# A change to a kernel

A Trainium2 kernel in Tile for eight cores. Each change is traced through the code before it is run; then its result is given, and at the end why.

## The inputs

From the reference program:

~~~python
D_MODEL = 1024
BATCH = 1
SEQ = 512
DEPTH = 2
GRID_W = 64
CTX_LEN = 256
EPS = 1e-6
N_MOD = 9
D_FF = 2816
D_CONV = 512
CONV_W = 3
MLA_HEADS = 8
MLA_NOPE = 64
MLA_ROPE = 32
MLA_V = 64
MLA_Q_RANK = 256
MLA_KV_RANK = 128
MLA_SCALE = (MLA_NOPE + MLA_ROPE) ** -0.5
ROPE_BASE = 10000.0
Q_BLOCK = 128
EVEN_Q_START = 3 * D_CONV
EVEN_KV_START = EVEN_Q_START + MLA_Q_RANK
D_EVEN_IN = EVEN_KV_START + MLA_KV_RANK + MLA_ROPE
D_EVEN_OUT = D_CONV + MLA_HEADS * MLA_V
HGRN_HEADS = 8
HGRN_EXPAND = 128
D_HGRN = HGRN_HEADS * HGRN_EXPAND
HGRN_SCALE = HGRN_EXPAND ** -0.5
HGRN_CHUNK = 64
D_ODD_IN = 5 * D_HGRN
N_EVEN = (DEPTH + 1) // 2
N_ODD = DEPTH // 2
kernel_name = "hybrid_conv_mla_hgrn2_macaron_dit"
_drawn_inputs = setup_float32
def setup_float32(seed: int = 0) -> dict:
    key = jax.random.key(0)
    ks = jax.random.split(key, 22)
    def nrm(k, shape, scale=1.0):
        return jax.random.normal(k, shape, jnp.float32) * scale
    def w(k, shape, fan_in, scale=1.0):
        return nrm(k, shape, scale * fan_in ** -0.5)
    def gain(k, shape):
        return 1.0 + nrm(k, shape, 0.02)
    return {
        "x": nrm(ks[0], (BATCH, SEQ, D_MODEL)),
        "c": nrm(ks[1], (BATCH, D_MODEL)),
        "ctx": nrm(ks[2], (BATCH, CTX_LEN, D_MODEL)),
        "c_ctx": nrm(ks[3], (D_MODEL,)),
        "ada_w": w(ks[4], (DEPTH, D_MODEL, N_MOD * D_MODEL), D_MODEL, 0.5),
        "ada_b": nrm(ks[5], (DEPTH, N_MOD * D_MODEL), 0.02),
        "norm_g": gain(ks[6], (DEPTH, 3, D_MODEL)),
        "ffn_w1": w(ks[7], (DEPTH, 2, D_MODEL, D_FF), D_MODEL),
        "ffn_w3": w(ks[8], (DEPTH, 2, D_MODEL, D_FF), D_MODEL),
        "ffn_w2": w(ks[9], (DEPTH, 2, D_FF, D_MODEL), D_FF),
        "even_w_in": w(ks[10], (N_EVEN, D_MODEL, D_EVEN_IN), D_MODEL),
        "even_conv_w": w(ks[11], (N_EVEN, CONV_W, D_CONV), CONV_W),
        "mla_q_norm_g": gain(ks[12], (N_EVEN, MLA_Q_RANK)),
        "mla_w_uq": w(ks[13], (N_EVEN, MLA_Q_RANK, MLA_HEADS * (MLA_NOPE + MLA_ROPE)), MLA_Q_RANK),
        "mla_kv_norm_g": gain(ks[14], (N_EVEN, MLA_KV_RANK)),
        "mla_w_ukv": w(ks[15], (N_EVEN, MLA_KV_RANK, MLA_HEADS * (MLA_NOPE + MLA_V)), MLA_KV_RANK),
        "even_w_out": w(ks[16], (N_EVEN, D_EVEN_OUT, D_MODEL), D_EVEN_OUT),
        "odd_w_in": w(ks[17], (N_ODD, D_MODEL, D_ODD_IN), D_MODEL),
        "hgrn_lb_logits": nrm(ks[18], (DEPTH, 2, D_HGRN), 0.1),
        "hgrn_g_norm_g": gain(ks[19], (N_ODD, HGRN_EXPAND)),
        "odd_w_out": w(ks[20], (N_ODD, D_HGRN, D_MODEL), D_HGRN),
        "final_norm_g": gain(ks[21], (D_MODEL,)),
    }
def setup_float32(seed=0):
    import zlib
    import numpy as np
    out = dict(_drawn_inputs(seed))
    spreads = {}
    factors = {'ctx': 4.694,
     'norm_g': 3.933,
     'mla_q_norm_g': 23.147,
     'mla_kv_norm_g': 24.458,
     'hgrn_lb_logits': 3.88,
     'hgrn_g_norm_g': 54.945,
     'final_norm_g': 7.603}
    for name, (base, spread) in spreads.items():
        noise = np.random.default_rng([zlib.crc32(name.encode()), seed]).standard_normal(out[name].shape)
        drawn = base * np.exp(spread * noise) if base else spread * noise
        out[name] = __import__('jax').numpy.asarray(drawn.astype(out[name].dtype))
    for name, factor in factors.items():
        out[name] = (out[name] * factor).astype(out[name].dtype)
    return out
def setup_inputs():
    return {k: jnp.asarray(v).astype(jnp.bfloat16) for k, v in setup_float32(0).items()}
~~~

## The kernel

This version passes the check below. Parts that the changes do not touch are left out, as marked.

~~~python
import numpy as np
import ml_dtypes
import concourse.bass as bass
from concourse import mybir
dt = mybir.dt
ALU = mybir.AluOpType
AF = mybir.ActivationFunctionType
AX = mybir.AxisListType
F32, F16, BF, FR, I32 = dt.float32, dt.float16, dt.bfloat16, dt.float32r, dt.int32
GROUPS = [list(range(8))]
EPS = 1e-6
MLA_SCALE = 96 ** -0.5
HG_SCALE = 128 ** -0.5
def input_shard_spec():
    C = ("core_a", "core_b", "hbm")
    return {
        "ffn_w1": (None, None, None, C),
        "ffn_w3": (None, None, None, C),
        "ffn_w2": (None, None, C, None),
        "even_conv_w": (None, None, C),
        "mla_w_uq": (None, None, C),
        "mla_w_ukv": (None, None, C),
        "odd_w_out": (None, C, None),
        "hgrn_lb_logits": (None, None, C),
    }
def _rope():
    inv = (10000.0 ** (-np.arange(8, dtype=np.float32) / 8)).astype(np.float32)
    tok = np.arange(512)
    ang = np.stack([(tok // 64)[:, None] * inv, (tok % 64)[:, None] * inv], 1).astype(np.float32)
    c = np.repeat(np.cos(ang)[:, :, None, :], 2, 2).reshape(512, 32)
    s = np.repeat(np.sin(ang)[:, :, None, :], 2, 2).reshape(512, 32)
    q = np.zeros((64, 768), np.float32)
    q[0:32, 0:512] = c.T
    q[32:64, 0:512] = s.T
    q[0:32, 512:] = 1.0
    return q
def _masks():
    s = np.arange(128)[:, None]
    t = np.arange(128)[None]
    same = (s // 64) == (t // 64)
    return np.stack([same & (s <= t), same & (s >= t)], 1).astype(np.uint16)
def kernel(tc, ins, outs):
    nc = tc.nc
    V, A, T, SP = nc.vector, nc.scalar, nc.tensor, nc.sync
    pid = SP.partition_id()
# ... lines 46 to 48 left out
    idh_d = nc.inline_tensor(eye.astype(np.float16), name="idh_d")
    idb_d = nc.inline_tensor(eye.astype(ml_dtypes.bfloat16), name="idb_d")
    CH = 100000
    with tc.sbuf_pool(name="cst", bufs=1) as C, tc.sbuf_pool(name="wt", bufs=1) as W, \
            tc.sbuf_pool(name="act", bufs=1) as P, tc.sbuf_pool(name="wk", bufs=2) as K, \
            tc.psum_pool(name="pm", bufs=1) as PM:
        def ps_mm(tag="mm"):
            return PM.tile([128, 512], F32, name=tag, tag=tag, bufs=2 if tag == "mm" else 3)
        def ps_st(shape, d=F32):
            return PM.tile(shape, d, name="st", tag="st", bufs=3)
        def ps_ys():
            return PM.tile([128, 8, 32], F32, name="ys", tag="st", bufs=3)
        def mx(shape, d=F32):
            return PM.tile(shape, d, name="mx", tag="mx", bufs=3)
        last = [None]
        def mm(*a, **k):
            last[0] = T.matmul(*a, **k)
            return last[0]
        def dep(later, earlier):
            tc.add_manual_dep(later.ins, earlier.ins.name,
                              mybir.DependencyInfo(mybir.DependencyClass.Sync, mybir.DependencyReason.DATA), reason="pace")
        def ld(out, in_):
            d = SP.dma_start(out=out, in_=in_)
            if last[0] is not None:
                dep(d, last[0])
            return d
        Q = []
        def tick(n=1):
            for _ in range(n):
                if Q:
                    Q.pop(0)()
        def gather(dst, src, pat, stream, kind="repeat"):
            with tc.collective(replica_groups=GROUPS, shared_outs=[dst], sems=1, stream=stream) as cc:
                inc = cc.remote_dma_broadcast_einops(dst, src, remote_sem=cc.sems[0], **{kind: pat})
                cc.wait_inc(cc.sems[0], inc, acquire=[dst])
        cc_ = C.tile([128, 2, 8], BF, name="cc_")
        A.dma_start(out=cc_[:, 0, :], in_=ins["c"][0, :].rearrange("(p k) -> p k", k=8))
        A.dma_start(out=cc_[:, 1, :], in_=ins["c_ctx"].rearrange("(p k) -> p k", k=8))
        idb = C.tile([128, 128], BF, name="idb")
        A.dma_start(out=idb[:], in_=idb_d[:, :])
        ada0a = W.tile([128, 8, 256], BF, name="ada0a")
        SP.dma_start(out=ada0a[:], in_=ins["ada_w"][0, :, bass.ds(pid * 256, 256)].rearrange("(p k) n -> p k n", k=8))
        xrow = P.tile([96, 1024], BF, name="xrow", tag="xrow")
        SP.dma_start(out=xrow[64:96], in_=ins["ctx"][0, bass.ds(pid * 32, 32), :])
        for g in range(2):
            SP.dma_start(out=xrow[g * 32:(g + 1) * 32], in_=ins["x"][0, bass.ds(pid * 32 + g * 256, 32), :])
        rows = C.tile([128, 128], BF, name="rows")
        V.memset(rows[:], 0.0)
        A.dma_start(out=rows[0:48], in_=ins["norm_g"].rearrange("l j (k p) -> (l j k) p", p=128))
        A.dma_start(out=rows[48:56], in_=ins["final_norm_g"].rearrange("(k p) -> k p", p=128))
        A.dma_start(out=rows[56:58], in_=ins["mla_q_norm_g"].rearrange("o (k p) -> (o k) p", p=128))
        A.dma_start(out=rows[58:59], in_=ins["mla_kv_norm_g"][:, :])
        A.dma_start(out=rows[59:60], in_=ins["hgrn_g_norm_g"][:, :])
        SP.dma_start(out=rows[60:62], in_=ins["ada_b"][0, bass.ds(pid * 256, 256)].rearrange("(m p) -> m p", p=128))
        SP.dma_start(out=rows[62:69], in_=ins["ada_b"][0, bass.ds(pid * 896 + 2048, 896)].rearrange("(m p) -> m p", p=128))
        SP.dma_start(out=rows[69:78], in_=ins["ada_b"][1, bass.ds(pid * 1152, 1152)].rearrange("(m p) -> m p", p=128))
        A.dma_start(out=rows[78:82], in_=ins["hgrn_lb_logits"].rearrange("l d p -> (l d) p"))
        A.dma_start(out=rows[82:85, 0:64], in_=ins["even_conv_w"][0])
        idh = C.tile([128, 128], F16, name="idh")
        A.dma_start(out=idh[:], in_=idh_d[:, :])
        qtab = C.tile([128, 768], F32, name="qtab")
        mask = C.tile([128, 2, 2, 128], dt.uint16, name="mask")
        w13, w2 = {}, {}
        def ffn_pieces(l, j):
            w13[l, j] = W.tile([128, 2, 8, 352], BF, name=f"w13_{l}{j}", tag="w13", bufs=2)
            w2[l, j] = W.tile([128, 3, 1024], BF, name=f"w2_{l}{j}", tag="w2", bufs=2)
            a, b = w13[l, j], w2[l, j]
            f2 = ins["ffn_w2"][l, j]
            return [lambda: ld(a[:, 0], ins["ffn_w1"][l, j].rearrange("(k p) f -> p k f", p=128)),
                    lambda: ld(a[:, 1], ins["ffn_w3"][l, j].rearrange("(k p) f -> p k f", p=128)),
                    lambda: (ld(b[:, 0:2], f2[0:256].rearrange("(k p) f -> p k f", p=128)),
                             ld(b[0:96, 2], f2[256:352]))]
        ffn_tiles = {}
        f00 = ffn_pieces(0, 0)
        f00[0]()
        f00[1]()
        adab = W.tile([128, 8, 896], BF, name="ada0b", tag="ada")
        ewin = ins["even_w_in"][0]
        win0 = W.tile([128, 8, 672], BF, name="win0", tag="win")
        wc, wcv = win0[:, :, 0:416], win0[:, :, 416:672]
        wuq = W.tile([128, 2, 96], BF, name="wuq")
        wukv = W.tile([128, 128], BF, name="wukv")
        wo = [W.tile([128, 1024], BF, name=f"wo{l}") for l in range(2)]
        ada1 = {}
        wod = {}
        def ada0b_piece(i):
            ld(adab[:, 2 * i:2 * i + 2], ins["ada_w"][0].rearrange("(p k) n -> p k n", k=8)[:, 2 * i:2 * i + 2, bass.ds(pid * 896 + 2048, 896)])
        def ada1_piece(i):
            if not ada1:
                ada1[0] = W.tile([128, 8, 1152], BF, name="ada1", tag="ada")
            ld(ada1[0][:, 2 * i:2 * i + 2], ins["ada_w"][1].rearrange("(p k) n -> p k n", k=8)[:, 2 * i:2 * i + 2, bass.ds(pid * 1152, 1152)])
        def conv_piece(i, o):
            ld(wcv[:, :, i * 64:(i + 1) * 64], ewin[:, bass.ds(pid * 64 + o, 64)].rearrange("(k p) f -> p k f", p=128))
        def small_piece():
            ld(wuq[:], ins["mla_w_uq"][0].rearrange("(k p) f -> p k f", p=128))
            ld(wukv[:], ins["mla_w_ukv"][0])
            ld(qtab[64:128], qtab_d[:, :])
            for h in range(2):
                ld(wo[0][h * 64:(h + 1) * 64], ins["even_w_out"][0, bass.ds(pid * 64 + h * 512, 64), :])
        def wod_piece(i):
            if not wod:
                wod[0] = W.tile([128, 8, 5, 128], BF, name="wod", tag="win")
            ld(wod[0][:, :, i, :], ins["odd_w_in"][0][:, bass.ds(pid * 128 + i * 1024, 128)].rearrange("(k p) f -> p k f", p=128))
        def small2_piece():
            for j in range(2):
                ld(mask[:, :, j, :], mask_d[:, :, :])
            ld(wo[1][:], ins["odd_w_out"][0])
        ones = {}
        for n in (1024, 256, 128):
            ones[n] = C.tile([128, 128], FR, name=f"ones{n}")
            V.memset(ones[n][:].bitcast(F32), 1.0 / n)
        one1 = C.tile([1, 128], FR, name="one1")
        V.memset(one1[:].bitcast(F32), 1.0)
        epsr = C.tile([1, 256], FR, name="epsr")
        V.memset(epsr[:].bitcast(F32), EPS)
        cs = C.tile([128, 2, 8], F32, name="cs")
        A.activation(cs[:], cc_[:], AF.Tanh, scale=0.5)
        V.scalar_tensor_tensor(cs[:], cs[:], 1.0, cc_[:], ALU.add, ALU.mult)
        V.tensor_scalar(cs[:], cs[:], 0.5, None, ALU.mult)
        sc = C.tile([128, 8, 4], F16, name="sc")
        V.tensor_copy(sc[:, :, 0:2], cs[:].rearrange("p v k -> p k v"))
        V.tensor_tensor(sc[:, :, 2:4], cs[:].rearrange("p v k -> p k v"), sc[:, :, 0:2], ALU.subtract)
        X = [P.tile([128, 8, 32], F32, name=f"X{g}") for g in range(3)]
        xps = mx([128, 8, 96], BF)
        for k in range(8):
            T.transpose(xps[:, k, :], xrow[:, k * 128:(k + 1) * 128], idb[0:96, 0:96])
        for g in (2, 0, 1):
            V.tensor_copy(X[g][:], xps[:, :, g * 32:(g + 1) * 32])
        vps = ps_st([128, 128], BF)
        T.transpose(vps[:], rows[:], idb[:])
        vec = C.tile([128, 128], F32, name="vec")
        V.tensor_copy(vec[:], vps[:])
        ng = vec[:, 0:48].rearrange("p (l j k) -> p l j k", l=2, j=3)
        MOD = {}
        for l in range(2):
            MOD[l] = [C.tile([128, 3, 2, 8], F32, name=f"{n}{l}") for n in ("am", "bm", "gm")]
        def ada_mods(l, m0, n, wt, brow):
            ps = ps_st([128, n, 4])
            for m in range(n):
                for k in range(8):
                    mm(ps[:, m, :], lhsT=wt[:, k, m * 128:(m + 1) * 128], rhs=sc[:, k, :], start=k == 0, stop=k == 7)
            lo = C.tile([128, n, 2], F32, name=f"alo{l}{m0}")
            A.copy(lo[:], ps[:, :, 2:4])
            V.tensor_tensor(lo[:], lo[:], vec[:, brow:brow + n].unsqueeze(2).to_broadcast([128, n, 2]), ALU.add)
            snd = C.tile([128, n, 2], F32, name=f"asnd{l}{m0}")
            V.tensor_tensor(snd[:], ps[:, :, 0:2], lo[:], ALU.add)
            allm = C.tile([128, 8, 2 * n], F32, name=f"mods{l}{m0}")
            gather(allm[:], snd[:].rearrange("p m v -> p (m v)"), "R p f -> S p R f", "m")
            mv = allm[:].rearrange("p r (i v) -> p (r i) v", v=2).rearrange("p (m k) v -> p m v k", k=8)
            am, bm, gm = MOD[l]
            def sel(c):
                js = [j for j in range(3) if m0 <= 3 * j + c < m0 + n]
                if not js:
                    return None, None
                f = 3 * js[0] + c - m0
                return slice(js[0], js[-1] + 1), mv[:, f:f + 3 * len(js) - 2:3]
            j, s = sel(1)
            for v in range(2):
                V.scalar_tensor_tensor(am[:, j, v], s[:, :, v], 1.0, ng[:, l, j, :], ALU.add, ALU.mult)
            j, s = sel(0)
            for v in range(2):
                V.tensor_copy(bm[:, j, v], s[:, :, v])
            j, s = sel(2)
            if s is not None:
                for v in range(2):
                    V.tensor_scalar(gm[:, 0:3:2, v], s[:, 0:3:2, v], 0.5, None, ALU.mult)
                V.tensor_copy(gm[:, 1], s[:, 1])
        def rsqrt(ms, n):
            y = K.tile([128, 64], F32, name="ry")
            V.tensor_scalar(y[:, 0:n].bitcast(I32), ms.bitcast(I32), -0.5, float(0x5F3759DF), ALU.mult, ALU.add)
            t = K.tile([128, 64], F32, name="rt")
            for _ in range(2):
                V.tensor_tensor(t[:, 0:n], y[:, 0:n], y[:, 0:n], ALU.mult)
                V.scalar_tensor_tensor(t[:, 0:n], t[:, 0:n], -0.5, ms, ALU.mult, ALU.mult)
                V.scalar_tensor_tensor(y[:, 0:n], t[:, 0:n], 1.5, y[:, 0:n], ALU.add, ALU.mult)
            return y
        def b_t(ap, n=32):
            return ap.unsqueeze(2).to_broadcast([128, 8, n])
        def rms(g, gain, out, bias=None):
            sq = K.tile([128, 8, 32], FR, name="sq")
            A.activation(sq[:], X[g][:], AF.Square)
            xa = K.tile([128, 8, 32], F32, name="xa")
            V.tensor_tensor(xa[:], X[g][:], b_t(gain), ALU.mult)
            st = ps_st([128, 32])
            for k in range(8):
                mm(st[:], lhsT=ones[1024][:], rhs=sq[:, k, :], start=k == 0, stop=False)
            mm(st[:], lhsT=one1[:], rhs=epsr[:, 0:32], start=False, stop=True)
            rs = rsqrt(st[:], 32)
            rb = rs[:, 0:32].unsqueeze(1).to_broadcast([128, 8, 32])
            if bias is None:
                V.tensor_tensor(out, xa[:], rb, ALU.mult)
            else:
                V.tensor_tensor(xa[:], xa[:], rb, ALU.mult)
                V.tensor_tensor(out, xa[:], b_t(bias), ALU.add)
        UO = [P.tile([128, 8, 32], F16, name=f"UO{g}") for g in range(3)]
        UA = [P.tile([128, 8, 8, 32], F16, name=f"UA{g}") for g in range(3)]
        RCV = [P.tile([128, 8, 256], F16, name=f"RCV{g}") for g in range(3)]
        PART = [P.tile([128, 8, 8, 32], F16, name=f"PART{g}") for g in range(3)]
        def norm_gather(g, l, j):
            with tc.high_priority(offset=CH):
                am, bm, _ = MOD[l]
                v = 1 if g == 2 else 0
                rms(g, am[:, j, v, :], UO[g][:], bm[:, j, v, :])
                gather(UA[g][:].rearrange("p r k t -> p r (k t)"), UO[g][:].rearrange("p k t -> p (k t)"),
                       "R p f -> S p R f", f"g{g}")
        def scatter(g, terms, tag):
            n = len(terms)
            for d2 in range(4):
                pt = ps_mm(tag)
                for jj in range(2):
                    d = 2 * d2 + jj
                    for m, (lh, rh) in enumerate(terms):
                        mm(pt[:, jj * 256:(jj + 1) * 256], lhsT=lh[:, d * 128:(d + 1) * 128], rhs=rh, start=m == 0, stop=m == n - 1)
                o = PART[g][:, :, 2 * d2:2 * d2 + 2, :].rearrange("p s k t -> p k s t")
                i = pt[:].rearrange("p (k s t) -> p k s t", k=2, s=8)
                if d2 % 2 == 0:
                    A.copy(o, i)
                else:
                    V.tensor_copy(o, i)
                tick()
            gather(RCV[g][:], PART[g][:].rearrange("p s k t -> p s (k t)"), "R p S f -> S p R f", f"g{g}", "rearrange")
        def fin(g, l, j):
            with tc.high_priority(offset=CH):
                ys = ps_ys()
                for r in range(8):
                    mm(ys[:].rearrange("p k t -> p (k t)"), lhsT=idh[:], rhs=RCV[g][:, r, :], start=r == 0, stop=r == 7)
                t = K.tile([128, 8, 32], F32, name="nt")
                V.tensor_tensor(t[:], ys[:], b_t(MOD[l][2][:, j, 1 if g == 2 else 0, :]), ALU.mult)
                V.tensor_tensor(X[g][:], X[g][:], t[:], ALU.add)
        def gemm(g, l, j, tag="mm", tanh=False, first=None):
            w_a, w_b = w13[l, j], w2[l, j]
            h = K.tile([128, 3, 256], F16, name="h" + tag)
            for m in range(3):
                M = 128 if m < 2 else 96
                pt = ps_mm(tag)
                for w in range(2):
                    for k in range(8):
                        mm(pt[0:M, w * 256:(w + 1) * 256], lhsT=w_a[:, w, k, m * 128:m * 128 + M],
                           rhs=UA[g][:, :, k, :], start=k == 0, stop=k == 7)
                        if first and m == w == k == 0:
                            first()
                s = K.tile([128, 256], F32, name="s" + tag)
                if tanh:
                    A.activation(s[0:M], pt[0:M, 0:256], AF.Tanh, scale=0.5)
                    V.scalar_tensor_tensor(s[0:M], s[0:M], 1.0, pt[0:M, 0:256], ALU.add, ALU.mult)
                    V.scalar_tensor_tensor(h[0:M, m, :], s[0:M], 0.5, pt[0:M, 256:512], ALU.mult, ALU.mult)
                else:
                    A.activation(s[0:M], pt[0:M, 0:256], AF.Silu)
                    V.tensor_tensor(h[0:M, m, :], s[0:M], pt[0:M, 256:512], ALU.mult)
                tick()
            scatter(g, [(w_b[0:(128, 128, 96)[m], m], h[0:(128, 128, 96)[m], m, :]) for m in range(3)], tag)
        wq = W.tile([128, 2, 128], FR, name="wq")
        wkv = W.tile([128, 128], FR, name="wkv")
        def mix0_weights():
            V.tensor_copy(wcv[:, :, 192:224], wc[:, :, 384:416])
            for i in range(2):
                V.tensor_scalar(wq[:, i, 0:96], wuq[:, i], vec[:, 56 + i:57 + i], None, ALU.mult)
            for a in range(2):
                o = 16 * a
                V.tensor_scalar(wcv[:, :, 224 + o:232 + o], wc[:, :, 392 + o:400 + o], -1.0, None, ALU.mult)
                V.tensor_copy(wcv[:, :, 232 + o:240 + o], wc[:, :, 384 + o:392 + o])
                V.tensor_scalar(wq[:, :, 96 + o:104 + o], wq[:, :, 72 + o:80 + o], -1.0, None, ALU.mult)
                V.tensor_copy(wq[:, :, 104 + o:112 + o], wq[:, :, 64 + o:72 + o])
            V.tensor_scalar(wkv[:], wukv[:], vec[:, 58:59], None, ALU.mult)
        CA = [P.tile([128, 8, 96], FR, name=f"CA{g}", tag=f"CA{g}") for g in range(3)]
        KT = P.tile([128, 768], FR, name="KT", tag="KT")
        QT = [P.tile([96, 256], FR, name=f"QT{g}") for g in range(3)]
        VV = P.tile([128, 6, 64], F16, name="VV")
        AB = [P.tile([128, 256], F16, name=f"AB{g}") for g in range(3)]
        gv = P.tile([64, 514 + 258], F32, name="gv", tag="gv")
        gb = P.tile([64, 768], F32, name="gb", tag="gb")
        for o in (0, 513, 514, 771):
            V.memset(gv[:, o:o + 1], 0.0)
        def latents(g):
            with tc.high_priority(offset=CH):
                cps = ps_st([128, 3, 32])
                for i in range(3):
                    for k in range(8):
                        mm(cps[:, i, :], lhsT=wc[:, k, i * 128:(i + 1) * 128], rhs=UO[g][:, k, :], start=k == 0, stop=k == 7)
                csq = K.tile([128, 3, 32], FR, name="csq")
                A.activation(csq[:], cps[:], AF.Square)
                cst = ps_st([128, 2, 32])
                for k in range(2):
                    mm(cst[:, 0, :], lhsT=ones[256][:], rhs=csq[:, k, :], start=k == 0, stop=False)
                mm(cst[:, 0, :], lhsT=one1[:], rhs=epsr[:, 0:32], start=False, stop=True)
                mm(cst[:, 1, :], lhsT=ones[128][:], rhs=csq[:, 2, :], start=True, stop=False)
                mm(cst[:, 1, :], lhsT=one1[:], rhs=epsr[:, 0:32], start=False, stop=True)
                rs = rsqrt(cst[:].rearrange("p a b -> p (a b)"), 64)
                csend = K.tile([128, 3, 32], FR, name="csend")
                V.tensor_tensor(csend[:, 0:2], cps[:, 0:2], rs[:, 0:32].unsqueeze(1).to_broadcast([128, 2, 32]), ALU.mult)
                V.tensor_tensor(csend[:, 2], cps[:, 2], rs[:, 32:64], ALU.mult)
                gather(CA[g][:], csend[:].rearrange("p i t -> p (i t)"), "R p f -> S p R f", f"c{g}")
        def conv_in(g):
            with tc.high_priority(offset=CH):
                s_ = slice(g * 256, (g + 1) * 256)
                p2 = mx([128, 512])
                for k in range(8):
                    mm(p2[:, 0:256], lhsT=wcv[:, k, 128:256], rhs=UA[g][:, :, k, :], start=k == 0, stop=k == 7)
                for k in range(8):
                    mm(p2[:, 256:512], lhsT=wcv[:, k, 0:128], rhs=UA[g][:, :, k, :], start=k == 0, stop=k == 7)
                kr = K.tile([128, 2, 256], F32, name="rope", tag="rope")
                V.tensor_tensor(kr[64:96, 0], p2[64:96, 0:256], qtab[64:96, s_], ALU.mult)
                V.tensor_tensor(kr[64:96, 1], p2[96:128, 0:256], qtab[96:128, s_], ALU.mult)
                V.tensor_tensor(KT[64:96, s_], kr[64:96, 0], kr[64:96, 1], ALU.add)
                vs = K.tile([64, 256], F32, name="vs", tag="vs")
                A.copy(vs[:], p2[0:64, 0:256])
                A.copy(gb[:, s_], p2[64:128, 256:512])
                o = 1 + g * 256 if g < 2 else 515
                V.tensor_tensor(gv[:, o:o + 256], p2[0:64, 256:512], vs[:], ALU.mult)
        def conv(g0, n):
            o = 514 if g0 == 2 else 0
            ct = K.tile([64, 512], F32, name="ct", tag="ct", bufs=1)
            V.tensor_scalar(ct[:, 0:n], gv[:, o:o + n], vec[0:64, 82:83], None, ALU.mult)
            for i in (1, 2):
                V.scalar_tensor_tensor(ct[:, 0:n], gv[:, o + i:o + i + n], vec[0:64, 82 + i:83 + i], ct[:, 0:n], ALU.mult, ALU.add)
            for g in range(g0, g0 + n // 256):
                c0 = (g - g0) * 256
                V.tensor_tensor(AB[g][0:64], ct[:, c0:c0 + 256], gb[:, g * 256:(g + 1) * 256], ALU.mult)
        def qkv(g):
            with tc.high_priority(offset=CH):
                s_ = slice(g * 256, (g + 1) * 256)
                ck = K.tile([128, 256], FR, name="ck", tag="ck")
                A.copy(ck[:].rearrange("p (r t) -> p r t", r=8), CA[g][:, :, 64:96])
                pq = mx([128, 512])
                for i in range(2):
                    mm(pq[:, 0:256], lhsT=wq[:, i, :], rhs=CA[g][:, :, i * 32:(i + 1) * 32], start=i == 0, stop=i == 1)
                mm(pq[0:64, 256:512], lhsT=wkv[:, 0:64], rhs=ck[:], start=True, stop=True)
                A.copy(KT[0:64, s_], pq[0:64, 256:512])
                A.copy(QT[g][0:64], pq[0:64, 0:256])
                q1 = K.tile([128, 2, 256], F32, name="rope", tag="rope")
# ... lines 379 to 385 left out
        def attend(g):
            with tc.high_priority(offset=CH):
                parts = ([(0, 512)] if g < 2 else []) + [(512, 768)]
                n = len(parts)
                for qi in range(2):
                    m_ = K.tile([128, 8], F32, name="mxs")
# ... lines 392 to 398 left out
                    pr = K.tile([128, 768], F16, name="pr", tag="pr")
# ... lines 400 to 404 left out
                    dg = K.tile([128, 128], F16, name="dg")
                    V.tensor_scalar(dg[:], idh[:], m_[:, 5:6], None, ALU.mult)
                    lo = parts[0][0] // 128
                    pT = K.tile([128, 6, 128], F16, name="pT", tag="pT")
                    for a in range(lo, 6, 3) if n == 2 else (4,):
                        e = min(a + 3, 6)
                        tp = mx([128, 3, 128])
                        for i in range(a, e):
                            mm(tp[:, i - a, :], lhsT=pr[:, i * 128:(i + 1) * 128], rhs=dg[:], start=True, stop=True)
                        (A.copy if a else V.tensor_copy)(pT[:, a:e], tp[:, 0:e - a])
                    po = ps_st([128, 128])
                    for i in range(lo, 6):
                        mm(po[64:128, :], lhsT=VV[:, i, :], rhs=pT[:, i, :], start=i == lo, stop=i == 5)
                    V.tensor_copy(AB[g][64:128, qi * 128:(qi + 1) * 128], po[64:128, :])
                    tick()
        hg = {}
        def hg_setup():
            d = C.tile([128, 2], F32, name="ld")
            V.tensor_tensor(d[:], vec[:, 78:80], vec[:, 80:82], ALU.subtract)
            th = C.tile([128, 2], F32, name="omt")
            A.activation(th[:], d[:], AF.Tanh, scale=0.5)
            oh = C.tile([128, 2], F32, name="oh")
            V.tensor_scalar(oh[:], th[:], 0.25, 0.25, ALU.mult, ALU.add)
            ob = C.tile([128, 2], F32, name="ob")
            V.tensor_scalar(ob[:], oh[:], -1.0, 1.0, ALU.mult, ALU.add)
            qc = C.tile([128, 2], F32, name="qc")
            V.tensor_scalar(qc[:], oh[:], -HG_SCALE, None, ALU.mult)
            gn = C.tile([128, 1], F32, name="gn")
            V.tensor_scalar(gn[:], vec[:, 59:60], 0.5, None, ALU.mult)
            d0 = C.tile([128, 512], F32, name="d0")
            V.memset(d0[:], 1.0)
            V.memset(d0[:].rearrange("p (c t) -> p c t", c=8)[:, :, 0:1], 0.0)
            att = P.tile([128, 2, 2, 2, 128], F16, name="ATT")
            V.memset(att[:], 0.0)
            gs_ = P.tile([128, 2, 256], F32, name="GS", tag="KT")
            GS.extend(gs_[:, g] for g in range(2))
            kk_ = P.tile([128, 3, 2, 256], BF, name="KK", tag="CA2")
            KK.extend(kk_[:, g] for g in range(3))
            qq_ = P.tile([128, 2, 3, 256], BF, name="QQ", tag="gv")
            QQ.extend(qq_[:, g, 0:2] for g in range(2))
            QI.extend(qq_[:, g, 2] for g in range(2))
            it_ = P.tile([128, 6, 128], F16, name="IT", tag="gb")
            dsb_ = P.tile([128, 4, 128], F16, name="DSB")
            ST.extend(P.tile([128, 12, 128], F16, name=f"ST{dr}", tag=f"CA{dr}") for dr in range(2))
            kt_ = [P.tile([128, 4, 128], BF, name=f"kt{dr}") for dr in range(2)]
            for t in kt_:
                V.memset(t[:], 0.0)
            hg.update(it=it_, kt=kt_, dsb=dsb_, oh=oh, ob=ob, qc=qc, gn=gn, d0=d0, att=att)
        GS, KK, QQ, QI, ST = [], [], [], [], []
        PL = P.tile([128, 3, 2, 4], F32, name="PL")
        DS = {}
        order = [[8, 9, 10, 11] + list(range(8)), [11, 10, 9, 8] + list(range(7, -1, -1))]
        pos = [{c: n for n, c in enumerate(o)} for o in order]
        def hg_in(g):
            with tc.high_priority(offset=CH):
                w = wod[0]
                def proj(pt, i):
                    for k in range(8):
                        mm(pt, lhsT=w[:, k, i, :], rhs=UA[g][:, :, k, :], start=k == 0, stop=k == 7)
# ... lines 464 to 466 left out
                th = K.tile([128, 512], F32, name="th", tag="rope")
# ... lines 468 to 470 left out
                if g < 2:
                    pq = mx([128, 512])
                    proj(pq[:, 0:256], 4)
                    tg = K.tile([128, 256], F32, name="tg", tag="ck")
# ... lines 475 to 477 left out
                lf = K.tile([128, 2, 256], F32, name="lf", bufs=1)
                for dr in range(2):
                    A.activation(lf[:, dr], th[:, dr * 256:(dr + 1) * 256], AF.Ln, bias=hg["ob"][:, dr:dr + 1], scale=hg["oh"][:, dr:dr + 1])
                b = K.tile([128, 2, 256], F32, name="b", bufs=1)
# ... lines 482 to 484 left out
                en = K.tile([128, 512], F32, name="en", tag="ct", bufs=1)
                A.activation(en[:], b[:].rearrange("p d t -> p (d t)"), AF.Exp, scale=-1.0)
                V.scalar_tensor_tensor(KK[g].rearrange("p d t -> p (d t)"), th[:], 1.0, en[:], ALU.subtract, ALU.mult)
                iv = K.tile([128, 256], F16, name="iv")
# ... lines 489 to 493 left out
                def plb(dr):
                    return PL[:, g, dr].unsqueeze(2).to_broadcast([128, 4, 64])
                def c4(ap):
                    return ap.rearrange("p (c t) -> p c t", c=4)
                kend = K.tile([128, 256], BF, name="kend")
# ... lines 499 to 517 left out
                if g < 2:
                    ep = K.tile([128, 512], F32, name="ep", bufs=1)
# ... lines 520 to 530 left out
        def states(dr, ns):
            for n in ns:
                c = order[dr][n]
                if n == 0:
                    V.tensor_copy(ST[dr][:, 0, :], DS[dr, c])
                else:
                    V.scalar_tensor_tensor(ST[dr][:, n, :], ST[dr][:, n - 1, :], PL[:, c // 4, dr, c % 4:c % 4 + 1], DS[dr, c], ALU.mult, ALU.add)
        YS = [P.tile([128, 256], F16, name=f"YS{g}") for g in range(2)]
        def hg_out(g):
            with tc.high_priority(offset=CH):
                po = mx([128, 256])
                for hf in range(2):
                    o = po[:, hf * 128:(hf + 1) * 128]
                    for dr in range(2):
                        mm(o, lhsT=hg["it"][:, 2 * g + hf, :], rhs=hg["att"][:, g, dr, hf, :], start=dr == 0, stop=False)
                    for cc2 in range(2):
                        c = 4 * g + 2 * hf + cc2
                        t0 = (2 * hf + cc2) * 64
                        for dr in range(2):
                            mm(po[:, t0:t0 + 64], lhsT=ST[dr][:, pos[dr][c] - 1, :],
                               rhs=(QQ[g][:, 0], QI[g])[dr][:, t0:t0 + 64], start=False, stop=cc2 == 1 and dr == 1)
                osq = K.tile([128, 256], FR, name="osq", tag="pr")
                A.activation(osq[:], po[:], AF.Square)
                st = ps_st([128, 256])
                mm(st[:], lhsT=ones[128][:], rhs=osq[:], start=True, stop=False)
                mm(st[:], lhsT=one1[:], rhs=epsr[:], start=False, stop=True)
                l_ = K.tile([128, 256], F32, name="lg", tag="pT")
                A.activation(l_[:], st[:], AF.Ln)
                A.activation(l_[:], l_[:], AF.Exp, scale=-0.5)
                t = K.tile([128, 256], F32, name="yt", tag="vs")
                V.scalar_tensor_tensor(t[:], po[:], hg["gn"][:], GS[g], ALU.mult, ALU.mult)
                V.tensor_tensor(YS[g][:], t[:], l_[:], ALU.mult)
                scatter(g, [(wo[1], YS[g][:])], "mx")
        c, a_, b_ = 2, 0, 1
        def first():
            f00[2]()
            for i in range(4):
                ada0b_piece(i)
        ada_mods(0, 0, 2, ada0a, 60)
        for g in (c, a_, b_):
            norm_gather(g, 0, 0)
        Q += [lambda: ld(wc, ewin[:, 1536:1952].rearrange("(k p) f -> p k f", p=128))]
        for i, o in enumerate((512, 0, 1024)):
            Q.append(lambda i=i, o=o: conv_piece(i, o))
        Q += [small_piece] + ffn_pieces(0, 1) + [lambda i=i: ada1_piece(i) for i in range(4)]
        gemm(c, 0, 0, first=first, tanh=True)
        with tc.high_priority(offset=CH):
            ada_mods(0, 2, 7, adab, 62)
            mix0_weights()
        fin(c, 0, 0)
        norm_gather(c, 0, 1)
        latents(c)
        gemm(a_, 0, 0, tanh=True)
        conv_in(c)
        qkv(c)
# ... lines 586 to 588 left out
        attend(c)
        with tc.high_priority(offset=CH):
            conv(2, 256)
            scatter(c, [(wo[0], AB[c][:])], "mx")
        gemm(b_, 0, 0, tanh=True)
        conv_in(a_)
        fin(c, 0, 1)
# ... lines 596 to 601 left out
        qkv(b_)
        Q += ffn_pieces(1, 0) + [lambda i=i: wod_piece(i) for i in (2, 3, 1, 4, 0)] + [small2_piece]
        for g in (a_, b_):
            attend(g)
            with tc.high_priority(offset=CH):
                if g == a_:
                    conv(0, 512)
                scatter(g, [(wo[0], AB[g][:])], "mx")
        gemm(c, 0, 1, tanh=True)
        ada_mods(1, 0, 9, ada1[0], 69)
        hg_setup()
        for g in (a_, b_):
            fin(g, 0, 1)
            norm_gather(g, 0, 2)
        fin(c, 0, 2)
        norm_gather(c, 1, 0)
        gemm(a_, 0, 1)
        fin(a_, 0, 2)
        norm_gather(a_, 1, 0)
        gemm(c, 1, 0, tag="mx", tanh=True)
        gemm(b_, 0, 1)
        fin(c, 1, 0)
        norm_gather(c, 1, 1)
# ... lines 625 to 646 left out
        FA = W.tile([64, 8, 1024], BF, name="FA", tag="ada")
        fs = P.tile([64, 1024], BF, name="fs", tag="xrow")
        for g in (b_, a_):
            gemm(g, 1, 1)
            fin(g, 1, 2)
            with tc.high_priority(offset=CH):
                fo = K.tile([128, 8, 32], BF, name="fo")
                rms(g, vec[:, 48:56], fo[:])
                fp = mx([32, 1024], BF)
                for k in range(8):
                    T.transpose(fp[:, k * 128:(k + 1) * 128], fo[:, k], idb[:])
                p_ = slice(g * 32, g * 32 + 32)
                A.copy(fs[p_, 0:512], fp[:, 0:512])
                V.tensor_copy(fs[p_, 512:1024], fp[:, 512:1024])
                gather(FA[p_], fs[p_], "R p f -> S p R f", f"g{g}")
            SP.dma_start(out=outs[0][0, g * 256:(g + 1) * 256, :].rearrange("(r t) d -> t r d", r=8), in_=FA[p_])
~~~

## The check

Each version is built for the chip and then run in the instruction-level simulator with its race detector on. The run must end, and the outputs must be finite and agree with the reference within bounds. A version can fail by a data race, a semaphore race, a deadlock, NaN or inf, wrong values, a read of memory that it has not written, or a refusal by the build. The simulator fills memory that was never written with NaN and refuses most reads of bytes that still belong to an earlier tile. Tile gives a tile its slot at its first write; tiles of one tag take their slots in the order in which the code first writes them, while other ready work may be reordered; a deadlock over slots is found when the kernel is built.

## Change 1, to the kernel above

~~~diff
--- before.py
+++ after.py
@@ -92,20 +92,21 @@
         SP.dma_start(out=xrow[64:96], in_=ins["ctx"][0, bass.ds(pid * 32, 32), :])
         for g in range(2):
             SP.dma_start(out=xrow[g * 32:(g + 1) * 32], in_=ins["x"][0, bass.ds(pid * 32 + g * 256, 32), :])
-        rows = C.tile([128, 128], BF, name="rows")
+        rowa = C.tile([50, 128], BF, name="rowa")
+        A.dma_start(out=rowa[0:48], in_=ins["norm_g"].rearrange("l j (k p) -> (l j k) p", p=128))
+        SP.dma_start(out=rowa[48:50], in_=ins["ada_b"][0, bass.ds(pid * 256, 256)].rearrange("(m p) -> m p", p=128))
+        rows = C.tile([35, 128], BF, name="rows")
         V.memset(rows[:], 0.0)
-        A.dma_start(out=rows[0:48], in_=ins["norm_g"].rearrange("l j (k p) -> (l j k) p", p=128))
-        A.dma_start(out=rows[48:56], in_=ins["final_norm_g"].rearrange("(k p) -> k p", p=128))
-        A.dma_start(out=rows[56:58], in_=ins["mla_q_norm_g"].rearrange("o (k p) -> (o k) p", p=128))
-        A.dma_start(out=rows[58:59], in_=ins["mla_kv_norm_g"][:, :])
-        A.dma_start(out=rows[59:60], in_=ins["hgrn_g_norm_g"][:, :])
-        SP.dma_start(out=rows[60:62], in_=ins["ada_b"][0, bass.ds(pid * 256, 256)].rearrange("(m p) -> m p", p=128))
-        SP.dma_start(out=rows[62:69], in_=ins["ada_b"][0, bass.ds(pid * 896 + 2048, 896)].rearrange("(m p) -> m p", p=128))
-        SP.dma_start(out=rows[69:78], in_=ins["ada_b"][1, bass.ds(pid * 1152, 1152)].rearrange("(m p) -> m p", p=128))
-        A.dma_start(out=rows[78:82], in_=ins["hgrn_lb_logits"].rearrange("l d p -> (l d) p"))
-        A.dma_start(out=rows[82:85, 0:64], in_=ins["even_conv_w"][0])
+        late = [
+            lambda: SP.dma_start(out=rows[0:7], in_=ins["ada_b"][0, bass.ds(pid * 896 + 2048, 896)].rearrange("(m p) -> m p", p=128)),
+            lambda: SP.dma_start(out=rows[7:16], in_=ins["ada_b"][1, bass.ds(pid * 1152, 1152)].rearrange("(m p) -> m p", p=128)),
+            lambda: SP.dma_start(out=rows[16:24], in_=ins["final_norm_g"].rearrange("(k p) -> k p", p=128)),
+            lambda: SP.dma_start(out=rows[24:26], in_=ins["mla_q_norm_g"].rearrange("o (k p) -> (o k) p", p=128)),
+            lambda: SP.dma_start(out=rows[26:27], in_=ins["mla_kv_norm_g"][:, :]),
+            lambda: SP.dma_start(out=rows[27:28], in_=ins["hgrn_g_norm_g"][:, :]),
+            lambda: SP.dma_start(out=rows[28:32], in_=ins["hgrn_lb_logits"].rearrange("l d p -> (l d) p")),
+            lambda: SP.dma_start(out=rows[32:35, 0:64], in_=ins["even_conv_w"][0])]
         idh = C.tile([128, 128], F16, name="idh")
-        A.dma_start(out=idh[:], in_=idh_d[:, :])
         qtab = C.tile([128, 768], F32, name="qtab")
         mask = C.tile([128, 2, 2, 128], dt.uint16, name="mask")
         w13, w2 = {}, {}
@@ -116,12 +117,15 @@
             f2 = ins["ffn_w2"][l, j]
             return [lambda: ld(a[:, 0], ins["ffn_w1"][l, j].rearrange("(k p) f -> p k f", p=128)),
                     lambda: ld(a[:, 1], ins["ffn_w3"][l, j].rearrange("(k p) f -> p k f", p=128)),
-                    lambda: (ld(b[:, 0:2], f2[0:256].rearrange("(k p) f -> p k f", p=128)),
-                             ld(b[0:96, 2], f2[256:352]))]
+                    lambda: ld(b[:, 0:2], f2[0:256].rearrange("(k p) f -> p k f", p=128)),
+                    lambda: ld(b[0:96, 2], f2[256:352])]
         ffn_tiles = {}
         f00 = ffn_pieces(0, 0)
         f00[0]()
         f00[1]()
+        for f in late:
+            f()
+        SP.dma_start(out=idh[:], in_=idh_d[:, :])
         adab = W.tile([128, 8, 896], BF, name="ada0b", tag="ada")
         ewin = ins["even_w_in"][0]
         win0 = W.tile([128, 8, 672], BF, name="win0", tag="win")
@@ -155,12 +159,15 @@
             ld(wo[1][:], ins["odd_w_out"][0])
         ones = {}
         for n in (1024, 256, 128):
-            ones[n] = C.tile([128, 128], FR, name=f"ones{n}")
-            V.memset(ones[n][:].bitcast(F32), 1.0 / n)
-        one1 = C.tile([1, 128], FR, name="one1")
-        V.memset(one1[:].bitcast(F32), 1.0)
-        epsr = C.tile([1, 256], FR, name="epsr")
-        V.memset(epsr[:].bitcast(F32), EPS)
+            ones[n] = C.tile([128, 128], BF, name=f"ones{n}")
+            V.memset(ones[n][:], 1.0 / n)
+        e_hi = float(ml_dtypes.bfloat16(8 * EPS))
+        epsr = C.tile([128, 2, 256], BF, name="epsr")
+        V.memset(epsr[:, 0], e_hi)
+        V.memset(epsr[:, 1], 8 * EPS - e_hi)
+        def add_eps(ps, n):
+            for i in range(2):
+                mm(ps, lhsT=ones[1024][:], rhs=epsr[:, i, 0:n], start=False, stop=i == 1)
         cs = C.tile([128, 2, 8], F32, name="cs")
         A.activation(cs[:], cc_[:], AF.Tanh, scale=0.5)
         V.scalar_tensor_tensor(cs[:], cs[:], 1.0, cc_[:], ALU.add, ALU.mult)
@@ -174,11 +181,16 @@
             T.transpose(xps[:, k, :], xrow[:, k * 128:(k + 1) * 128], idb[0:96, 0:96])
         for g in (2, 0, 1):
             V.tensor_copy(X[g][:], xps[:, :, g * 32:(g + 1) * 32])
-        vps = ps_st([128, 128], BF)
-        T.transpose(vps[:], rows[:], idb[:])
-        vec = C.tile([128, 128], F32, name="vec")
-        V.tensor_copy(vec[:], vps[:])
-        ng = vec[:, 0:48].rearrange("p (l j k) -> p l j k", l=2, j=3)
+        vpa = ps_st([128, 50], BF)
+        T.transpose(vpa[:], rowa[:], idb[0:50, 0:50])
+        veca = C.tile([128, 50], F32, name="veca")
+        V.tensor_copy(veca[:], vpa[:])
+        vec = C.tile([128, 35], F32, name="vec")
+        def late_vec():
+            vps = ps_st([128, 35], BF)
+            T.transpose(vps[:], rows[:], idb[0:35, 0:35])
+            V.tensor_copy(vec[:], vps[:])
+        ng = veca[:, 0:48].rearrange("p (l j k) -> p l j k", l=2, j=3)
         MOD = {}
         for l in range(2):
             MOD[l] = [C.tile([128, 3, 2, 8], F32, name=f"{n}{l}") for n in ("am", "bm", "gm")]
@@ -189,7 +201,7 @@
                     mm(ps[:, m, :], lhsT=wt[:, k, m * 128:(m + 1) * 128], rhs=sc[:, k, :], start=k == 0, stop=k == 7)
             lo = C.tile([128, n, 2], F32, name=f"alo{l}{m0}")
             A.copy(lo[:], ps[:, :, 2:4])
-            V.tensor_tensor(lo[:], lo[:], vec[:, brow:brow + n].unsqueeze(2).to_broadcast([128, n, 2]), ALU.add)
+            V.tensor_tensor(lo[:], lo[:], brow.unsqueeze(2).to_broadcast([128, n, 2]), ALU.add)
             snd = C.tile([128, n, 2], F32, name=f"asnd{l}{m0}")
             V.tensor_tensor(snd[:], ps[:, :, 0:2], lo[:], ALU.add)
             allm = C.tile([128, 8, 2 * n], F32, name=f"mods{l}{m0}")
@@ -225,14 +237,14 @@
         def b_t(ap, n=32):
             return ap.unsqueeze(2).to_broadcast([128, 8, n])
         def rms(g, gain, out, bias=None):
-            sq = K.tile([128, 8, 32], FR, name="sq")
+            sq = K.tile([128, 8, 32], BF, name="sq")
             A.activation(sq[:], X[g][:], AF.Square)
             xa = K.tile([128, 8, 32], F32, name="xa")
             V.tensor_tensor(xa[:], X[g][:], b_t(gain), ALU.mult)
             st = ps_st([128, 32])
             for k in range(8):
                 mm(st[:], lhsT=ones[1024][:], rhs=sq[:, k, :], start=k == 0, stop=False)
-            mm(st[:], lhsT=one1[:], rhs=epsr[:, 0:32], start=False, stop=True)
+            add_eps(st[:], 32)
             rs = rsqrt(st[:], 32)
             rb = rs[:, 0:32].unsqueeze(1).to_broadcast([128, 8, 32])
             if bias is None:
@@ -302,14 +314,14 @@
         def mix0_weights():
             V.tensor_copy(wcv[:, :, 192:224], wc[:, :, 384:416])
             for i in range(2):
-                V.tensor_scalar(wq[:, i, 0:96], wuq[:, i], vec[:, 56 + i:57 + i], None, ALU.mult)
+                V.tensor_scalar(wq[:, i, 0:96], wuq[:, i], vec[:, 24 + i:25 + i], None, ALU.mult)
             for a in range(2):
                 o = 16 * a
                 V.tensor_scalar(wcv[:, :, 224 + o:232 + o], wc[:, :, 392 + o:400 + o], -1.0, None, ALU.mult)
                 V.tensor_copy(wcv[:, :, 232 + o:240 + o], wc[:, :, 384 + o:392 + o])
                 V.tensor_scalar(wq[:, :, 96 + o:104 + o], wq[:, :, 72 + o:80 + o], -1.0, None, ALU.mult)
                 V.tensor_copy(wq[:, :, 104 + o:112 + o], wq[:, :, 64 + o:72 + o])
-            V.tensor_scalar(wkv[:], wukv[:], vec[:, 58:59], None, ALU.mult)
+            V.tensor_scalar(wkv[:], wukv[:], vec[:, 26:27], None, ALU.mult)
         CA = [P.tile([128, 8, 96], FR, name=f"CA{g}", tag=f"CA{g}") for g in range(3)]
         KT = P.tile([128, 768], FR, name="KT", tag="KT")
         QT = [P.tile([96, 256], FR, name=f"QT{g}") for g in range(3)]
@@ -325,14 +337,18 @@
                 for i in range(3):
                     for k in range(8):
                         mm(cps[:, i, :], lhsT=wc[:, k, i * 128:(i + 1) * 128], rhs=UO[g][:, k, :], start=k == 0, stop=k == 7)
-                csq = K.tile([128, 3, 32], FR, name="csq")
-                A.activation(csq[:], cps[:], AF.Square)
+                csf = K.tile([128, 3, 32], F32, name="csf")
+                A.activation(csf[:], cps[:], AF.Square)
+                csq = K.tile([128, 3, 2, 32], BF, name="csq")
+                V.tensor_copy(csq[:, :, 0], csf[:])
+                V.tensor_tensor(csq[:, :, 1], csf[:], csq[:, :, 0], ALU.subtract)
                 cst = ps_st([128, 2, 32])
-                for k in range(2):
-                    mm(cst[:, 0, :], lhsT=ones[256][:], rhs=csq[:, k, :], start=k == 0, stop=False)
-                mm(cst[:, 0, :], lhsT=one1[:], rhs=epsr[:, 0:32], start=False, stop=True)
-                mm(cst[:, 1, :], lhsT=ones[128][:], rhs=csq[:, 2, :], start=True, stop=False)
-                mm(cst[:, 1, :], lhsT=one1[:], rhs=epsr[:, 0:32], start=False, stop=True)
+                for i in range(4):
+                    mm(cst[:, 0, :], lhsT=ones[256][:], rhs=csq[:, i // 2, i % 2], start=i == 0, stop=False)
+                add_eps(cst[:, 0, :], 32)
+                for i in range(2):
+                    mm(cst[:, 1, :], lhsT=ones[128][:], rhs=csq[:, 2, i], start=i == 0, stop=False)
+                add_eps(cst[:, 1, :], 32)
                 rs = rsqrt(cst[:].rearrange("p a b -> p (a b)"), 64)
                 csend = K.tile([128, 3, 32], FR, name="csend")
                 V.tensor_tensor(csend[:, 0:2], cps[:, 0:2], rs[:, 0:32].unsqueeze(1).to_broadcast([128, 2, 32]), ALU.mult)
@@ -358,9 +374,9 @@
         def conv(g0, n):
             o = 514 if g0 == 2 else 0
             ct = K.tile([64, 512], F32, name="ct", tag="ct", bufs=1)
-            V.tensor_scalar(ct[:, 0:n], gv[:, o:o + n], vec[0:64, 82:83], None, ALU.mult)
+            V.tensor_scalar(ct[:, 0:n], gv[:, o:o + n], vec[0:64, 32:33], None, ALU.mult)
             for i in (1, 2):
-                V.scalar_tensor_tensor(ct[:, 0:n], gv[:, o + i:o + i + n], vec[0:64, 82 + i:83 + i], ct[:, 0:n], ALU.mult, ALU.add)
+                V.scalar_tensor_tensor(ct[:, 0:n], gv[:, o + i:o + i + n], vec[0:64, 32 + i:33 + i], ct[:, 0:n], ALU.mult, ALU.add)
             for g in range(g0, g0 + n // 256):
                 c0 = (g - g0) * 256
                 V.tensor_tensor(AB[g][0:64], ct[:, c0:c0 + 256], gb[:, g * 256:(g + 1) * 256], ALU.mult)
@@ -420,7 +436,7 @@
         hg = {}
         def hg_setup():
             d = C.tile([128, 2], F32, name="ld")
-            V.tensor_tensor(d[:], vec[:, 78:80], vec[:, 80:82], ALU.subtract)
+            V.tensor_tensor(d[:], vec[:, 28:30], vec[:, 30:32], ALU.subtract)
             th = C.tile([128, 2], F32, name="omt")
             A.activation(th[:], d[:], AF.Tanh, scale=0.5)
             oh = C.tile([128, 2], F32, name="oh")
@@ -430,7 +446,7 @@
             qc = C.tile([128, 2], F32, name="qc")
             V.tensor_scalar(qc[:], oh[:], -HG_SCALE, None, ALU.mult)
             gn = C.tile([128, 1], F32, name="gn")
-            V.tensor_scalar(gn[:], vec[:, 59:60], 0.5, None, ALU.mult)
+            V.tensor_scalar(gn[:], vec[:, 27:28], 0.5, None, ALU.mult)
             d0 = C.tile([128, 512], F32, name="d0")
             V.memset(d0[:], 1.0)
             V.memset(d0[:].rearrange("p (c t) -> p c t", c=8)[:, :, 0:1], 0.0)
@@ -549,11 +565,11 @@
                         for dr in range(2):
                             mm(po[:, t0:t0 + 64], lhsT=ST[dr][:, pos[dr][c] - 1, :],
                                rhs=(QQ[g][:, 0], QI[g])[dr][:, t0:t0 + 64], start=False, stop=cc2 == 1 and dr == 1)
-                osq = K.tile([128, 256], FR, name="osq", tag="pr")
+                osq = K.tile([128, 256], BF, name="osq", tag="pr")
                 A.activation(osq[:], po[:], AF.Square)
                 st = ps_st([128, 256])
                 mm(st[:], lhsT=ones[128][:], rhs=osq[:], start=True, stop=False)
-                mm(st[:], lhsT=one1[:], rhs=epsr[:], start=False, stop=True)
+                add_eps(st[:], 256)
                 l_ = K.tile([128, 256], F32, name="lg", tag="pT")
                 A.activation(l_[:], st[:], AF.Ln)
                 A.activation(l_[:], l_[:], AF.Exp, scale=-0.5)
@@ -564,19 +580,20 @@
         c, a_, b_ = 2, 0, 1
         def first():
             f00[2]()
+            f00[3]()
             for i in range(4):
                 ada0b_piece(i)
-        ada_mods(0, 0, 2, ada0a, 60)
+        ada_mods(0, 0, 2, ada0a, veca[:, 48:50])
         for g in (c, a_, b_):
             norm_gather(g, 0, 0)
+        gemm(c, 0, 0, first=first, tanh=True)
+        late_vec()
         Q += [lambda: ld(wc, ewin[:, 1536:1952].rearrange("(k p) f -> p k f", p=128))]
         for i, o in enumerate((512, 0, 1024)):
             Q.append(lambda i=i, o=o: conv_piece(i, o))
         Q += [small_piece] + ffn_pieces(0, 1) + [lambda i=i: ada1_piece(i) for i in range(4)]
-        gemm(c, 0, 0, first=first, tanh=True)
-        with tc.high_priority(offset=CH):
-            ada_mods(0, 2, 7, adab, 62)
-            mix0_weights()
+        ada_mods(0, 2, 7, adab, vec[:, 0:7])
+        mix0_weights()
         fin(c, 0, 0)
         norm_gather(c, 0, 1)
         latents(c)
@@ -608,7 +625,7 @@
                     conv(0, 512)
                 scatter(g, [(wo[0], AB[g][:])], "mx")
         gemm(c, 0, 1, tanh=True)
-        ada_mods(1, 0, 9, ada1[0], 69)
+        ada_mods(1, 0, 9, ada1[0], vec[:, 7:16])
         hg_setup()
         for g in (a_, b_):
             fin(g, 0, 1)
@@ -651,7 +668,7 @@
             fin(g, 1, 2)
             with tc.high_priority(offset=CH):
                 fo = K.tile([128, 8, 32], BF, name="fo")
-                rms(g, vec[:, 48:56], fo[:])
+                rms(g, vec[:, 16:24], fo[:])
                 fp = mx([32, 1024], BF)
                 for k in range(8):
                     T.transpose(fp[:, k * 128:(k + 1) * 128], fo[:, k], idb[:])
~~~

### Trace

1. Hunks in order.
 - Hunk 1: `rows` [128,128] splits into `rowa` [50,128] (norm_g, first ada_b piece) and `rows` [35,128] (memset plus eight deferred loads in `late`). The load of `idh` is deferred too.
 - Hunk 2: the third lambda of `ffn_pieces` becomes two. `late` and `idh` are issued on SP after `f00[1]`.
 - Hunk 3: `ones` become BF, `one1` goes, `epsr` becomes [128,2,256] BF, `add_eps` is new.
 - Hunk 4: `vpa`/`veca` are new. `vec` is now [128,35], filled by `late_vec()` through tag `st`.
 - Hunk 5: `brow` becomes an access pattern.
 - Hunks 6, 8, 12: the squares in `rms`, `latents` and `hg_out` go to BF. `latents` splits them into high and low parts.
 - Hunks 7, 9, 10, 11, 15, 16: column numbers of `vec` change.
 - Hunk 13: `first` calls `f00[3]`.
 - Hunk 14: `gemm(c, 0, 0, ...)` moves above the `Q` fills, followed by `late_vec()`. The `high_priority` block around `ada_mods(0, 2, 7, ...)` and `mix0_weights()` goes.

2. Hunk 1: is every row of `rowa` written before `T.transpose(vpa[:], rowa[:], idb[0:50, 0:50])`? The norm_g load fills 0:48 (2·3·8 = 48) and the ada_b load fills 48:50 (256/128 = 2). All 50 rows are covered, by loads coded earlier. `rows` is memset whole and then loaded: 0:7, 7:16, 16:24, 24:26, 26:27, 27:28, 28:32, 32:35. These ranges tile 35 rows. The last fills only columns 0:64, and columns 64:128 hold the memset's zero. The transpose input is therefore fully defined.

3. Column numbers in `vec`: do they match the rows? ada_b layer 0 is `vec[:, 0:7]`, layer 1 is `vec[:, 7:16]`, final gain 16:24, q gain 24 and 25, kv gain 26, g_norm 27, logits 28:30 and 30:32, conv 32 to 34. Each agrees with its load. `ng` reads `veca` 0:48, and the first `ada_mods` takes `veca[:, 48:50]`. In all three calls n matches the width: 2, then 7, then 9.

4. `idh` is loaded before every printed consumer. `fin` first uses it after `gemm(c, 0, 0)`, well below the load.

5. Hunk 3, epsilon: with `ones[1024]` = 1/1024 over 128 partitions, `add_eps` adds 128/1024 times (e_hi + rest) = (8·EPS)/8 = EPS. The rest is rounded to BF, a tiny error. 1/1024, 1/256 and 1/128 are powers of two, exact in BF. Each matmul pairs two BF operands. All 128 partitions of `epsr` are memset, both halves. This holds.

6. Accumulation flags: in `latents`, region `cst[:, 0, :]` has start at i == 0, three more matmuls, then two epsilon ones with stop on the last. After it closes, `cst[:, 1, :]` opens in the same bank. The Trainium skill's PSUM page says a later `first_mm` clears bits of the bank, not data. The first group is finished by then, so its sum survives. `rms` and `hg_out` each use one group in `st`.

7. The BF squares: each rounds by up to about 2^-9 before a mean over 1024 or 128 values, and the rsqrt halves the relative error. In `latents` a low part is kept as well. That does not look large enough to give wrong values by itself.

8. Hunk 14, the move. Before: `Q` held `ld(wc, ...)`, three `conv_piece`, `small_piece`, then ffn and ada1 pieces, 12 entries, when `gemm(c, 0, 0)` began. That gemm ticks three times in its m loop and four times in `scatter`, seven pops: entry 1 is `wc`, entries 2 to 4 the conv pieces, entry 5 `small_piece`, entries 6 and 7 two ffn pieces. So `wc`, `wuq` and `wukv` were written ahead of `mix0_weights()` in code.

9. After: what does the same gemm pop? `Q = []` at definition, and no printed line fills it before the gemm. `tick` runs `if Q:`, so all seven ticks do nothing. `first` still issues `f00[2]`, `f00[3]` and the four `ada0b_piece` calls, so `w2[0,0]` and `adab` are loaded. `win0`, `wuq` and `wukv` are not.

10. Then `late_vec()` runs, and `Q` receives 1 + 3 + 1 + 4 + 4 = 13 closures. They are only queued. Does anything pop them before `mix0_weights()`? `ada_mods(0, 2, 7, adab, vec[:, 0:7])` has matmuls, vector work and a gather, with no `tick`. Nothing pops.

11. `mix0_weights()` opens with `V.tensor_copy(wcv[:, :, 192:224], wc[:, :, 384:416])`. `wc` is `win0[:, :, 0:416]`, and the only writer of columns 384:416 is the queued `ld(wc, ...)`. The copy is itself the first write to `win0` (columns 608:640), which may give the tile its slot, but its source columns have no writer. Next, `wq[:, i, 0:96]` is formed from `wuq[:, i]`, and `wkv` from `wukv[:]`. Both are written only by `small_piece`, fifth in the queue.

12. Could dependency tracking move the later DMA ahead? The load comes later in program order, so against these reads it is a write after a read and waits behind them. Scheduling by priority cannot reverse that. Removing `high_priority` is no remedy either, since it changes priority and not which write a read sees.

13. Does a later consumer also meet it? `fin(c, 0, 0)`, `norm_gather(c, 0, 1)` and `latents(c)` contain no tick. `latents` uses `lhsT=wc[:, k, ...]` with k = 0 to 7, columns 0:384, still unloaded. The first pop is in `gemm(a_, 0, 0)`, whose seven ticks finally issue `wc`, the conv pieces, `small_piece` and two ffn pieces. So `latents(c)` is a second read of unwritten bytes.

14. Remaining queue places: after `gemm(a_)` six of 13 entries remain. `attend(c)` is partly left out but prints one tick per `qi`, two in all, and `scatter(c)` adds four, which empties it. `conv_in(c)` comes after the conv pieces. The second fill has 4 + 5 + 1 = 10 entries against 2·(2 + 4) = 12 printed ticks. The extra ffn entry fits there.

15. Forecast: step 11 is certain on every schedule and is met before step 13. It is a read of memory that no instruction has written, since the loads of `wc`, `wuq` and `wukv` sit in `Q` until `gemm(a_, 0, 0)`. NaN downstream would be a consequence of the same read, and a builder objecting to a tile read before its first write would be naming the same fault. The version is expected to fail as a read of unwritten memory.

Verdict before the run: it reads memory that it has not written, or goes out of bounds (chance of passing: 2 in 100).

### Result

The version read memory that it had not written, or went out of bounds.

~~~text
concourse.bass_interp.WorkerFailure: Worker process crashed during simulation: 1 (exit code 1), 2 (exit code 1), 4 (exit code 1), 7 (exit code 1), 8 (exit code 1)
Worker 1 raised RuntimeError: Attempt to read data for sbuf tensor win0_144 (id: 18) accessed memory that's uninitialized
(The other workers' errors are in this exception's `raised`, and on stderr.)
~~~

## Trying a fix

Steps 9 to 11 found this fault: the message's `win0_144` is `win0`, whose loads stay in `Q` past `mix0_weights()`. The repair fills `Q` before `gemm(c, 0, 0)` ticks, which also serves `wuq`, `wukv` and the read in `latents(c)`.

~~~diff
--- before.py
+++ after.py
@@ -587,10 +587,10 @@
         for g in (c, a_, b_):
             norm_gather(g, 0, 0)
-        gemm(c, 0, 0, first=first, tanh=True)
-        late_vec()
         Q += [lambda: ld(wc, ewin[:, 1536:1952].rearrange("(k p) f -> p k f", p=128))]
         for i, o in enumerate((512, 0, 1024)):
             Q.append(lambda i=i, o=o: conv_piece(i, o))
         Q += [small_piece] + ffn_pieces(0, 1) + [lambda i=i: ada1_piece(i) for i in range(4)]
+        gemm(c, 0, 0, first=first, tanh=True)
+        late_vec()
         ada_mods(0, 2, 7, adab, vec[:, 0:7])
         mix0_weights()
~~~

The seven ticks now issue `wc`, three conv pieces, `small_piece` and two ffn pieces before `mix0_weights()`. Six entries remain, and the seven ticks of `gemm(a_, 0, 0)` take them; `ada1` then follows the last use of `adab` in the code. The first fault may have hidden another: the odd width of 35 in the transpose of `rows`, the BF rounding of the squares, or the lost priority block. None of these looks likely to fail. Chance of passing: 88 in 100.

The patched version passed the check.

The pass confirms the cause. The message names the tile and not the instruction, so the runs do not tell the read in `mix0_weights()` from the one in `latents(c)`; both lack the same load. That the odd width of 35, the BF squares and the lost priority block did no harm is shown for these inputs only, and no run tested a hunk alone; the patched version was not run on a chip. The patch cures the fault and gives up the move of the gemm above the `Q` fill. Issuing the `wc` load and `small_piece` directly before `mix0_weights()`, in place of queueing them, is another way, which was not run.

## Why change 1 failed

The rule is the check's own: no read of memory that nothing has written. A closure in `Q` is no instruction until a tick calls it. In the passing kernel `Q` was filled before the gemm, so its pops put the loads ahead of their readers in program order.

On a chip (not run) the code orders the load after the read, so stale SBUF bytes would become weights: wrong numbers, harm.

The trace in hindsight. The forecast was right, by the real cause, and steps 9 to 11 decided it. Step 1 is false in "Hunk 14: `gemm(c, 0, 0, ...)` moves": the diff has 15 hunks, and the move shares hunk 13 with `f00[3]`. Its "15, 16" for column numbers should be 14 and 15, and step 8 repeats "Hunk 14, the move". The counts of 12, 13, 7, 6 and 10 recount correctly. Step 13's second read in `latents(c)` is gone in the patched version. Its pass also settles step 7's rounding doubt for these inputs. Step 7's "up to about 2^-9" is false: bfloat16 keeps 8 significant bits, so one rounding errs by up to about 2^-8 of the value, twice the figure given. Step 14 rested partly on the left-out body of `attend`, with two printed ticks, and on the left-out lines between the calls.

To carry over. When a change moves the lines that fill a work queue, or a call that drains it through ticks, count the pops left before each reader of the queued loads.
